# A change to a kernel

A Trainium2 kernel in raw Bass. Each change is traced through the code before it is run; then its result is given, and at the end why.

## The inputs

From the reference program:

~~~python
D_MODEL = 1024
BATCH = 1
SEQ = 512
DEPTH = 1
DEC_BATCH = 1
DEC_SEQ = 512
PAST_LEN = 128
GRID_W = 64
N_MIXERS = 3
EPS = 1e-6
NA_HEADS = 16
NA_HEAD_DIM = D_MODEL // NA_HEADS
NA_MAX_KH = 8
NA_KW = 16
POOL_WINDOWS = (2, 4, 8, 16)
POOL_GROUPS = 4
POOL_GROUP_DIM = D_MODEL // POOL_GROUPS
GLA_HEADS = 4
GLA_DK = D_MODEL // 2
GLA_DV = D_MODEL
GLA_HEAD_K = GLA_DK // GLA_HEADS
GLA_HEAD_V = GLA_DV // GLA_HEADS
GLA_GATE_RANK = 16
GLA_GATE_TAU = 16.0
GLA_CHUNK = 64
GLA_IN_WIDTH = 2 * GLA_DK + 2 * GLA_DV + 2 * GLA_GATE_RANK
N_EXPERTS = 16
EC_CAPACITY = 2
D_EXPERT = 2048
kernel_name = 'hybrid_bidir_encoder_na_pool_gla_ec'
_drawn_inputs = setup_inputs
def setup_inputs(seed: int = 0) -> dict:
    key = jax.random.key(seed)
    ks = jax.random.split(key, 24)
    n_a, n_b, n_c = _mixer_counts()
    nrm = jax.random.normal
    f32 = jnp.float32
    return {
        'x_prompt': nrm(ks[0], (BATCH, SEQ, D_MODEL), f32),
        'x_sample': nrm(ks[1], (DEC_BATCH, DEC_SEQ, D_MODEL), f32),
        'norm_mix_g': 1.0 + 0.02 * nrm(ks[2], (DEPTH, D_MODEL), f32),
        'norm_ffn_g': 1.0 + 0.02 * nrm(ks[3], (DEPTH, D_MODEL), f32),
        'final_norm_g': 1.0 + 0.02 * nrm(ks[4], (D_MODEL,), f32),
        'na_w_qkv': nrm(ks[5], (n_a, D_MODEL, 3 * D_MODEL), f32) * D_MODEL ** -0.5,
        'na_rpb': 0.02 * nrm(ks[6], (n_a, NA_HEADS, 2 * NA_MAX_KH - 1, 2 * NA_KW - 1), f32),
        'na_w_o': nrm(ks[7], (n_a, D_MODEL, D_MODEL), f32) * D_MODEL ** -0.5,
        'pool_w': nrm(ks[8], (n_b, POOL_GROUPS, POOL_GROUP_DIM, POOL_GROUP_DIM), f32) * POOL_GROUP_DIM ** -0.5,
        'pool_scale': 1.0 + 0.02 * nrm(ks[9], (n_b, D_MODEL), f32),
        'gla_w_in': nrm(ks[10], (n_c, D_MODEL, GLA_IN_WIDTH), f32) * D_MODEL ** -0.5,
        'gla_w_gate_f': nrm(ks[11], (n_c, GLA_GATE_RANK, GLA_DK), f32) * GLA_GATE_RANK ** -0.5,
        'gla_b_gate_f': 0.1 * nrm(ks[12], (n_c, GLA_DK), f32),
        'gla_w_gate_b': nrm(ks[13], (n_c, GLA_GATE_RANK, GLA_DK), f32) * GLA_GATE_RANK ** -0.5,
        'gla_b_gate_b': 0.1 * nrm(ks[14], (n_c, GLA_DK), f32),
        'gla_norm_g': 1.0 + 0.02 * nrm(ks[15], (n_c, GLA_DV), f32),
        'gla_w_o': nrm(ks[16], (n_c, GLA_DV, D_MODEL), f32) * GLA_DV ** -0.5,
        'router_w': nrm(ks[17], (DEPTH, D_MODEL, N_EXPERTS), f32) * D_MODEL ** -0.5,
        'moe_w_gate': nrm(ks[18], (DEPTH, N_EXPERTS, D_MODEL, D_EXPERT), f32) * D_MODEL ** -0.5,
        'moe_w_up': nrm(ks[19], (DEPTH, N_EXPERTS, D_MODEL, D_EXPERT), f32) * D_MODEL ** -0.5,
        'moe_w_down': nrm(ks[20], (DEPTH, N_EXPERTS, D_EXPERT, D_MODEL), f32) * D_EXPERT ** -0.5,
    }
def setup_inputs(seed=0):
    import zlib
    import numpy as np
    out = dict(_drawn_inputs(seed))
    spreads = {}
    factors = {'norm_mix_g': 5.91, 'norm_ffn_g': 3.479, 'final_norm_g': 2.87, 'na_rpb': 7.863}
    for name, (base, spread) in spreads.items():
        noise = np.random.default_rng([zlib.crc32(name.encode()), seed]).standard_normal(out[name].shape)
        drawn = base * np.exp(spread * noise) if base else spread * noise
        out[name] = __import__('jax').numpy.asarray(drawn.astype(out[name].dtype))
    for name, factor in factors.items():
        out[name] = (out[name] * factor).astype(out[name].dtype)
    return out
~~~

## The kernel

This version passes the check below. Parts that the changes do not touch are left out, as marked.

~~~python
import numpy as np
import concourse.bass as bass
from concourse import mybir
from contextlib import ExitStack
F32 = mybir.dt.float32
F32R = mybir.dt.float32r
U32 = mybir.dt.uint32
ALU = mybir.AluOpType
ACT = mybir.ActivationFunctionType
AX = mybir.AxisListType
P = 128
D = 1024
T = 512
# ... lines 14 to 20 left out
E = 16
CAP = 2 * T // E
F = 2048
EPS = 1e-6
# ... lines 25 to 36 left out
GC = GROUP * HD
RAW_SLOTS = 8
SLOTS = 4
PAIR = 2048
HALF = F // 2
BANK = 512
# ... lines 43 to 46 left out
W_JOBS = [(f"w{n}", b) for n, b in enumerate((0, 1, 5, 0, 1, 5, 0, 1))]
W_JOBS_THIRD = [(f"w{n}", b) for n, b in enumerate((5, 0, 1, 5, 0, 1, 5, 0))]
O_JOBS = [(f"o{n}", b) for n, b in enumerate((5, 0, 1, 5, 0, 1, 5, 0))]
# ... lines 50 to 64 left out
PIECES = 2 * TILES
# ... lines 66 to 88 left out
    bank = jobs[at][1]
# ... lines 90 to 92 left out
FIN_SQUARE = 1
WHOLE_PAIRS = (14, 15)
HT_AFTER = 6
QUARTER = 32
QUARTERS = P // QUARTER
PART_AT = P
LISTS = 2 * TRUNKS * E
PICK_STEPS = 3 * (CAP // 8) - 1
SCALED_TILES = (3, 6, 7, 5)
FINISHED_TILES = (0, 1, 2, 4)
# ... lines 103 to 108 stand in the diff
THIRD_KC = 4
FIRST_SPLIT = 4
TURN_BANK = 4
BIAS_MORE = 5
THIRD_BANKS = (5, 7)
FOURTH_BANKS = (0, 2)
LIST_BANKS = (4, 6)
TABLE_BANKS = (4, 6)
ROW_BANKS = (4, 6)
def encoder_kernel(nc, x, x_t, g_mix, g_ffn_col, g_ffn, g_fin, w_qkv, bias, w_o, router_w, w_gate, w_up, w_down, identity, y):
    h_dram = nc.dram_tensor("h_rows", [TRUNKS * T, D], F32).ap()
    u_dram = nc.dram_tensor("u_rows", [TRUNKS * T, D], F32).ap()
    wqkv_v = w_qkv.rearrange("(k p) n -> p k n", p=P)
    wo_v = w_o.rearrange("(k p) n -> p k n", p=P)
    with ExitStack() as ctx:
# ... lines 124 to 134 left out
        ssq = sb("ssq", [P, 28 + PIECES])
        var = sb("var", [P, 28])
        sdev = sb("sdev", [P, 28])
        rstd = sb("rstd", [P, 28])
        newt = sb("newt", [P, 3, 28])
# ... lines 140 to 144 left out
        with ExitStack() as attended:
            piece = attended.enter_context(nc.sbuf_tensor("piece", [P, D // 2], F32))
# ... lines 147 to 155 left out
        gate_w = sb("gate_w", [P, E])
# ... lines 157 to 163 left out
        xt_high, xt_rest = sb_line("xt_high", [P, D], F32R), sb_line("xt_rest", [P, D], F32R)
        ht_high, ht_rest = sb_line("ht_high", [P, D], F32R), sb_line("ht_rest", [P, D], F32R)
# ... lines 166 to 171 left out
        xh = sb_line("xh", [P, TILES, D])
        arena = sb_line("arena", [P, TILES, D])
# ... lines 174 to 212 left out
        def by_halves(buf, lo=0, hi=KC):
# ... lines 214 to 217 left out
        raws = [raw[:, j, :] for j in range(SLOTS)] + [raw_more[:, 0, :], raw_more[:, 1, :],
                                                       early[:, 0:PAIR], early[:, PAIR:2 * PAIR]]
        silu = xh[:, 1, :]
        hid = xh[:, 2, :]
        ys = xh[:, 3, :]
        whole = silu[:, 0:BANK]
# ... lines 224 to 229 left out
        last_h = v[:, :, :].rearrange("p i n -> p (i n)")
        ps = ctx.enter_context(nc.psum_tensor("ps", [P, 8 * BANK], F32))
        def bank(b, n=1):
            return ps[:, b * BANK:(b + n) * BANK]
# ... lines 234 to 236 left out
        wq_in = [sem(f"wq_in{part}") for part in range(Q_PARTS - 1)]
# ... lines 238 to 266 left out
        pair_used = sem("pair_used")
# ... lines 268 to 273 left out
        var_done = sem("var_done")
        sdev_done = sem("sdev_done")
        norm_step = sem("norm_step")
# ... lines 277 to 327 left out
        ssq_l = sem("ssq_l")
        rstd_l = sem("rstd_l")
        last_done = sem("last_done")
        h_done = sem("h_done")
        first_half_down = sem("first_half_down")
        last_step = sem("last_step")
# ... lines 334 to 340 left out
        tail_var, tail_sdev, tail_newt = tail[:, 0, :], tail[:, 1, :], tail[:, 2:5, :]
# ... lines 342 to 367 left out
        def _(sp):
# ... lines 369 to 377 left out
            def load_pair(e, i, src):
                sp.wait_ge(rest_done, SLOTS * (body_q(e, i) - RAW_SLOTS // SLOTS) + i % SLOTS + 1)
                r = i % RAW_SLOTS
                sp.dma_start(raws[r].rearrange("p (k n) -> p k n", k=src.shape[1]), src).then_inc(raw_in[r], 16)
            def load_first(i):
# ... lines 383 to 389 left out
                sp.dma_start(raws[i].rearrange("p (k n) -> p k n", k=src.shape[1]), src).then_inc(raw_in[i], 16)
# ... lines 391 to 422 left out
            def load_bias(b, g, p):
# ... lines 424 to 430 left out
                if p == 0:
                    sp.dma_start(bias_sb[:, :, :, :].rearrange("p a c k -> p a (c k)"),
                                 bias[h * P:(h + PAIRED) * P, :].rearrange("(a p) k -> p a k", p=P)).then_inc(bias_in[0], 16)
                    return
                whole, part = BIAS_MORE // 3, BIAS_MORE % 3
                sp.dma_start(bias_more[:, 0:3 * whole, :].rearrange("p c k -> p (c k)"), bias[h * P:(h + whole) * P, :]).then_inc(bias_in[1], 16)
                sp.dma_start(bias_more[:, 3 * whole:BIAS_MORE, :].rearrange("p c k -> p (c k)"),
                             bias[(h + whole) * P:(h + PAIRED) * P, 0:part * WIN]).then_inc(bias_in[1], 16)
                sp.dma_start(bias_tile(1, 1, 2), bias[(h + whole) * P:(h + PAIRED) * P, part * WIN:3 * WIN]).then_inc(bias_in[1], 16)
            def load_part(slot, part, parts, what, done):
                at, of = slice(part * PAIR // parts, (part + 1) * PAIR // parts), slice(part * KC // parts, (part + 1) * KC // parts)
                c = "qkv".index(what) * D
                sp.dma_start(raw[:, slot, at].rearrange("p (k n) -> p k n", n=GC), wqkv_v[:, of, c:c + GC]).then_inc(done, 16)
# ... lines 444 to 493 left out
            for jj in range(D_PAIRS // 2):
                sp.wait_ge(pair_used, 2 * (jj // 2 + 1))
                load_pair(0, GU_PAIRS + jj, down_rows(0, 0, jj))
            sp.wait_ge(pair_used, 4)
            load_pair(0, 10, gate_up_rows(1, 0, 0))
            load_pair(0, 11, gate_up_rows(1, 0, 1))
            sp.wait_ge(pair_used, GU_PAIRS)
# ... lines 501 to 532 left out
        def _(pool):
            def load_grow(g):
                pool.dma_start(grow[:, :], g.broadcast_to([P, D])).then_inc(grow_in, 16)
# ... lines 536 to 541 left out
            for b in range(TRUNKS):
# ... lines 543 to 546 left out
                if b + 1 < TRUNKS:
                    pool.wait_ge(s_mm, HEADS * (b + 1))
                    for n in range(2):
                        half = slice((1 - n) * KC // 2, (2 - n) * KC // 2)
                        src = x_t[D * (b + 1) + half.start * P:D * (b + 1) + half.stop * P, :]
                        pool.dma_start(xt_raw[:, half, :], src.rearrange("(k p) t -> p k t", p=P)).then_inc(next_xt_in[n], 16)
                else:
# ... lines 554 to 562 left out
                    nc.gpsimd.tensor_tensor(early_rows, early_rows, grow[0:CAP, :], ALU.mult).then_inc(early_scaled, 1)
# ... lines 564 to 583 left out
            def next_rows(e):
# ... lines 585 to 587 left out
                nc.gpsimd.tensor_tensor(xg, xg, grow[:, :], ALU.mult).then_inc(rows_scaled, 1)
            def scatter(e):
# ... lines 590 to 593 left out
                pool.indirect_dma_start(h_dram, bass.IndirectOffsetOnAxis(ap=rows[:, e:e + 1], axis=0), ys, None,
                                        compute_op=ALU.add).then_inc(scattered, 16)
# ... lines 596 to 603 left out
            load_grow(g_fin)
            pool.wait_ge(scattered, 16 * (E - 1))
            last_rows = bass.IndirectOffsetOnAxis(ap=rows[:, E - 1:E], axis=0)
            pool.indirect_dma_start(last_h, None, h_dram, last_rows).then_inc(last_in, 16)
            pool.wait_ge(grow_in, 16 * 2)
            for t in SCALED_TILES:
                pool.wait_ge(h_in[t // 2], 16)
                pool.wait_ge(ssq_f, SQUARE_ORDER.index(t) + 1)
# ... lines 612 to 618 stand in the diff
            def high(q, j):
                act.wait_ge(raw_in[j], 16 * (q + 1))
                nc.scalar.copy(w_high[:, j, :], raw[:, j, :]).then_inc(high_done, 1)
            def square(c, src, i, junk, done):
                nc.scalar.activation(junk, src[:, i, :], ACT.Square, accum_out=ssq[:, TILES * c + i:TILES * c + i + 1]).then_inc(done, 1)
            def first_root(lo):
                act.wait_ge(var_done, lo // 2 + 1)
                nc.scalar.activation(sdev[:, lo:lo + 2], var[:, lo:lo + 2], ACT.Sqrt).then_inc(sdev_done, 1)
            def root(c):
                act.wait_ge(var_done, c + 2)
                cols = slice(TILES * c, TILES * (c + 1) if c < 3 * TRUNKS else TILES * c + 1)
                into, of = (tail_sdev, tail_var) if c >= 2 * TRUNKS else (sdev, var)
                nc.scalar.activation(into[:, cols], of[:, cols], ACT.Sqrt).then_inc(sdev_done, 1)
            def exponentials(A, hh):
                act.wait_ge(nmx_done, A + hh + 1)
                for i in range(TILES):
                    nc.scalar.activation(scores[hh % 2][:, i, :], scores[hh % 2][:, i, :], ACT.Exp, bias=nmx[:, hh % 2, i:i + 1],
# ... lines 636 to 645 left out
            def copy_v(b, g, i):
                k = wait_full(act, b, g, f"v{i}")
                act.wait_ge(rstd_x, 2 + b)
                nc.scalar.activation(v_all[:, :, i, :], bank(k).rearrange("p (a n) -> p a n", a=SHARED), ACT.Copy,
                                     scale=rstd[:, TILES * b + i:TILES * b + i + 1]).then_inc(free[k], 1)
# ... lines 651 to 658 left out
            def next_high(b, g, last_job, what, of):
                if last_job is not None:
                    wait_full(act, b, g, last_job)
                n = pair_number(b, what, of)
# ... lines 663 to 668 left out
            def next_piece(n):
                if n:
                    act.wait_ge(piece_in, 16 * n)
                    nc.scalar.activation(piece[:, :], piece[:, :], ACT.Square, accum_out=ssq[:, 27 + n:28 + n]).then_inc(piece_done, 1)
                if n < PIECES:
                    if n:
                        act.wait_ge(piece_done, n)
                    act.dma_start(piece[:, :], x[T + n // 2 * P:T + (n // 2 + 1) * P, n % 2 * (D // 2):(n % 2 + 1) * (D // 2)]).then_inc(piece_in, 16)
            def split_x(n):
                act.wait_ge(next_xt_in[n], 16)
                for kc in SPLIT_ORDER[n * KC // 2:(n + 1) * KC // 2]:
                    nc.scalar.activation(ut_high[:, kc * T:(kc + 1) * T], xt_raw[:, kc, :], ACT.Copy,
                                         scale=g_col[:, kc:kc + 1]).then_inc(uth_done, 1)
            def first_high(slot, part, parts, ready, done):
                at = slice(part * PAIR // parts, (part + 1) * PAIR // parts)
# ... lines 684 to 693 left out
            def copy_h(b, i):
                act.wait_ge(rt_mm, 2 * (TILES * b + i) + 1)
                nc.scalar.copy(rt[i % 2][:, 0:BANK], bank(ROUTER_BANKS[i % 2])).then_inc(rt_act, 1)
# ... lines 697 to 699 left out
            def scale_h(b):
                act.wait_ge(rstd_done, b + 1)
                act.wait_ge(rt_used, TILES * (b + 1))
                for i in range(TILES):
                    at = TILES * (TRUNKS + b) + i
                    nc.scalar.activation(arena[:, i, :], xh[:, i, :], ACT.Copy, scale=rstd[:, at:at + 1]).then_inc(scaled, 1)
# ... lines 706 to 819 left out
            for kc in range(KC):
                if kc % 2 == 0:
                    part = kc // 2
# ... lines 823 to 826 left out
                nc.scalar.activation(ut_high[:, kc * T:(kc + 1) * T], xt_raw[:, kc, :], ACT.Copy,
                                     scale=g_col[:, kc:kc + 1]).then_inc(uth_done, 1)
# ... lines 829 to 881 left out
            def step_silu(s, used_by_gate_up, odd=0):
                act.wait_ge(pair_used, used_by_gate_up)
                if isinstance(s, int) and s == 0:
                    nc.scalar.activation(silu[CAP:P, BANK:HALF], ps[0:CAP, BANK:HALF], ACT.Silu).then_inc(silu_done, 1)
                    return
                if isinstance(s, int) and s == 1:
                    nc.scalar.activation(silu[:, BANK:HALF], bank(FOURTH_BANKS[0]), ACT.Silu).then_inc(silu_done, 1)
# ... lines 889 to 897 left out
            def hidden_high(s, odd, banks=6, used_by_down=None):
                act.wait_ge(ht_mm, s + 1)
                if used_by_down is not None:
                    act.wait_ge(pair_used, used_by_down)
                nc.scalar.copy(by_halves(ht[odd][0]), turned(banks)).then_inc(hth_done, 1)
            def result(e, used_by_down):
                act.wait_ge(pair_used, used_by_down)
                act.wait_ge(ys_free, e + 1)
                nc.scalar.activation(ys, bank(4, 2), ACT.Copy, scale=gate_w[:, bass.ds(e, 1)]).then_inc(ys_done, 1)
            def highs(e, lo, hi):
                for i in range(lo, hi):
                    q, before = (FRONT_Q + i // SLOTS, 0) if e is None else (body_q(e, i), body_turn(e, i))
                    split_first = isinstance(e, int) and e == 0 and i < GU_PAIRS
                    if not split_first:
                        act.wait_ge(pair_used, SLOTS * (q - FRONT_Q - 1) + i % SLOTS + 1)
# ... lines 913 to 940 left out
            nc.scalar.activation(silu[CAP:P, 0:BANK], ps[0:CAP, 0:BANK], ACT.Silu).then_inc(half_silu, 1)
# ... lines 942 to 990 left out
            nc.scalar.copy(xt_high[:, 0:BANK], bank(6)).then_inc(hth_done, 1)
            nc.scalar.copy(whole, bank(7)).then_inc(whole_done, 1)
            highs(E - 1, 13, 14)
            nc.scalar.preload_act_table(ACT.Sqrt)
            for t in SQUARE_ORDER[1:3]:
                h_square(t)
            root(4)
            for t in SQUARE_ORDER[3:]:
                h_square(t)
            root(5)
            def scale_tile(n):
                t = SCALED_TILES[n]
                act.wait_ge(rstd_f, t // TILES + 1)
                act.wait_ge(weighted, n + 1)
                part = h_rows[t // TILES][:, t % TILES, :]
# ... lines 1006 to 1012 stand in the diff
                scale_tile(n)
            act.wait_ge(ssq_f, FIN_TILES - 1)
# ... lines 1015 to 1021 stand in the diff
                dve.wait_ge(high_done, SLOTS * q + j + 1)
                src = homes[first] if first is not None else raws[j if r is None else r]
                nc.vector.tensor_tensor(w_rest[:, j, :], src, w_high[:, j, :].bitcast(F32), ALU.subtract).then_inc(rest_done, 1)
            def half_rest_of(q, j, half):
                at = slice(half * PAIR // 2, (half + 1) * PAIR // 2)
                dve.wait_ge(high_done, SLOTS * q + j + 1)
                return nc.vector.tensor_tensor(w_rest[:, j, at], raw[:, j, at], w_high[:, j, at].bitcast(F32), ALU.subtract)
            def first_over_rms(lo):
                cols, n = slice(lo, lo + 2), 2 * lo
                dve.wait_ge(ssq_xa, lo // 2 + 1)
                dve.wait_ge(ssq_xd, lo // 2 + 1)
                nc.vector.tensor_scalar(var[:, cols], ssq[:, cols], 1.0 / D, EPS, ALU.mult, ALU.add).then_inc(var_done, 1)
                dve.wait_ge(sdev_done, lo // 2 + 1)
                nc.vector.reciprocal(newt[:, 0, cols], sdev[:, cols]).then_inc(norm_step, 1)
                dve.wait_ge(norm_step, n + 1)
                nc.vector.tensor_tensor(newt[:, 1, cols], newt[:, 0, cols], newt[:, 0, cols], ALU.mult).then_inc(norm_step, 1)
                dve.wait_ge(norm_step, n + 2)
                nc.vector.tensor_tensor(newt[:, 2, cols], newt[:, 1, cols], var[:, cols], ALU.mult).then_inc(norm_step, 1)
                dve.wait_ge(norm_step, n + 3)
                nc.vector.tensor_scalar(newt[:, 1, cols], newt[:, 2, cols], -0.5, 1.5, ALU.mult, ALU.add).then_inc(norm_step, 1)
                dve.wait_ge(norm_step, n + 4)
                nc.vector.tensor_tensor(rstd[:, cols], newt[:, 0, cols], newt[:, 1, cols], ALU.mult).then_inc(rstd_x, 1)
            def mean_square(c):
                cols = slice(TILES * c, TILES * (c + 1) if c < 3 * TRUNKS else TILES * c + 1)
                if c < TRUNKS:
                    dve.wait_ge(piece_done, PIECES)
                    halves = ssq[:, 28:28 + PIECES].rearrange("p (i a) -> p i a", a=2)
                    nc.vector.tensor_reduce(ssq[:, cols], halves, AX.X, ALU.add).then_inc(ssq_xd, 1)
# ... lines 1050 to 1055 left out
                into = tail_var if c >= 2 * TRUNKS else var
                nc.vector.tensor_scalar(into[:, cols], ssq[:, cols], 1.0 / D, EPS, ALU.mult, ALU.add).then_inc(var_done, 1)
            def one_over_rms(c, mean_done=False):
                if not mean_done:
                    mean_square(c)
                cols = slice(TILES * c, TILES * (c + 1) if c < 3 * TRUNKS else TILES * c + 1)
                dve.wait_ge(sdev_done, c + 2)
                n = 4 * c + 4
                steps, of, root_of = (tail_newt, tail_var, tail_sdev) if c >= 2 * TRUNKS else (newt, var, sdev)
                nc.vector.reciprocal(newt[:, 0, cols], root_of[:, cols]).then_inc(norm_step, 1)
                dve.wait_ge(norm_step, n + 1)
                nc.vector.tensor_tensor(steps[:, 1, cols], newt[:, 0, cols], of[:, cols], ALU.mult).then_inc(norm_step, 1)
                dve.wait_ge(norm_step, n + 2)
                nc.vector.tensor_tensor(steps[:, 2, cols], newt[:, 0, cols], steps[:, 1, cols], ALU.mult).then_inc(norm_step, 1)
                dve.wait_ge(norm_step, n + 3)
                nc.vector.tensor_scalar(steps[:, 1, cols], steps[:, 2, cols], -0.5, 1.5, ALU.mult, ALU.add).then_inc(norm_step, 1)
                dve.wait_ge(norm_step, n + 4)
                done = (rstd_x, rstd_done, rstd_f, rstd_l)[c // TRUNKS]
                nc.vector.tensor_tensor(rstd[:, cols], newt[:, 0, cols], steps[:, 1, cols], ALU.mult).then_inc(done, 1)
                dve.wait_ge(done, c % TRUNKS + (2 if c < TRUNKS else 1))
            def normalise(c, dst, src, i, done):
                nc.vector.scalar_tensor_tensor(out=dst[:, i, :], in0=src[:, i, :], scalar=rstd[:, TILES * c + i:TILES * c + i + 1],
                                               in1=final_g, op0=ALU.mult, op1=ALU.mult).then_inc(done, 1)
            def biased(A, b, g, hh):
# ... lines 1080 to 1083 left out
                for i in range(TILES):
                    a, tile = i // HALF_TILES, HALF_TILES * half + i % HALF_TILES
                    nc.vector.tensor_tensor_reduce(out=scores[hh % 2][:, i, :], in0=bank(PAIR_BANKS[hh % 2], 2)[:, i * WIN:(i + 1) * WIN],
                                                   in1=bias_tile(p, a, KIND[tile]), scale=1.0, scalar=-3e38, op0=ALU.add,
                                                   op1=ALU.max, accum_out=mx[:, hh % 2, i:i + 1]).then_inc(max_done, 1)
                dve.wait_ge(max_done, TILES * (A + hh + 1))
                nc.vector.tensor_scalar(nmx[:, hh % 2, :], mx[:, hh % 2, :], -1.0, None, ALU.mult).then_inc(nmx_done, 1)
# ... lines 1091 to 1093 left out
            def normalise_rows(A, hh):
                s = hh % 2
                dve.wait_ge(exp_done, TILES * (A + hh + 1))
                nc.vector.reciprocal(rinv[:, s, :], psum_row[:, s, :]).then_inc(rinv_done, 1)
                dve.wait_ge(rinv_done, A + hh + 1)
                for i in range(TILES):
                    nc.vector.tensor_scalar(scores[s][:, i, :], scores[s][:, i, :], rinv[:, s, i:i + 1], None, ALU.mult).then_inc(norm_done, 1)
            def copy_k(b, g, m):
                k = wait_full(dve, b, g, f"k{m}")
                dve.wait_ge(rstd_t_done, b + 1)
                nc.vector.tensor_tensor(unsplit("k", m), bank(k), rstd_t, ALU.mult).then_inc(free[k], 1)
            def copy_q(b, g, m):
                k = wait_full(dve, b, g, f"q{m}")
                dve.wait_ge(rstd_t_done, b + 1)
                nc.vector.scalar_tensor_tensor(out=unsplit("q", m), in0=bank(k), scalar=HD ** -0.5, in1=rstd_t,
                                               op0=ALU.mult, op1=ALU.mult).then_inc(free[k], 1)
# ... lines 1110 to 1113 left out
            def add_out(b, g, what, lo, hi):
                for n in range(lo, hi):
                    k = wait_full(dve, b, g, f"{what}{n}")
                    part = xh[:, n // 2, (n % 2) * BANK:(n % 2 + 1) * BANK]
                    nc.vector.tensor_tensor(part, bank(k), part, ALU.add).then_inc(free[k], 1)
            def x_squares(i):
# ... lines 1120 to 1122 left out
                nc.vector.tensor_tensor_reduce(out=arena[:, 2, :], in0=xh[:, i, :], in1=xh[:, i, :], scale=1.0,
                                               scalar=0.0, op0=ALU.mult, op1=ALU.add, accum_out=ssq[:, i:i + 1]).then_inc(ssq_xd, 1)
            def diagonals(b):
                dve.wait_ge(rstd_x, 2 + b)
                for i in range(TILES):
                    nc.vector.tensor_scalar(diagonal[:, i * P:(i + 1) * P], ident[:, :], rstd[:, TILES * b + i:TILES * b + i + 1], None,
                                            ALU.mult).then_inc(diag_done, 1)
# ... lines 1130 to 1132 left out
            def copy_h(b, i):
                dve.wait_ge(rt_mm, 2 * (TILES * b + i) + 2)
                nc.vector.tensor_copy(rt[i % 2][:, BANK:2 * BANK], bank(ROUTER_BANKS[i % 2] + 1)).then_inc(rt_dve, 1)
# ... lines 1136 to 1139 left out
            def split_x(b, lo=0, hi=KC):
                for n in range(lo, hi):
                    dve.wait_ge(uth_done, KC * b + n + 1)
                    kc = SPLIT_ORDER[n] if b else n
                    nc.vector.scalar_tensor_tensor(out=ut_rest[:, kc * T:(kc + 1) * T], in0=xt_raw[:, kc, :],
                                                   scalar=g_col[:, kc:kc + 1], in1=ut_high[:, kc * T:(kc + 1) * T].bitcast(F32),
                                                   op0=ALU.mult, op1=ALU.subtract).then_inc(utr_done, 1)
            def copy_last_k(b, g):
                dve.wait_ge(full[K_BANK], jobs_before(b, g, K_BANK))
                k = FIRST_K_BANK if b == 0 and g == 0 else K_BANK
                nc.vector.tensor_tensor(unsplit("k", 1), bank(k), rstd_t, ALU.mult).then_inc(free[K_BANK], 1)
# ... lines 1151 to 1341 left out
            def tables(b):
                link(nc.vector.tensor_scalar(topt[:, 0, :], topi[:, :], GRID_W - 1, ROWS.bit_length() - 1, ALU.bitwise_and, ALU.logical_shift_left))
                link(nc.vector.tensor_scalar(topt[:, 1, :], topi[:, :], GRID_W.bit_length() - 1, None, ALU.logical_shift_right))
                for h in range(2):
                    lists = slice(h * n, (h + 1) * n)
                    parts = [ordered(topt[:, a, :], h) for a in range(2)]
                    nc.vector.tensor_tensor(gi[lists, :, :], *parts, ALU.add).then_inc(top_done, 1)
                    if b == 0:
                        nc.vector.tensor_copy(gv[lists, :, :], ordered(topv, h)).then_inc(top_done, 1)
            def merge(b):
# ... lines 1352 to 1358 left out
                if b:
                    nc.vector.scalar_tensor_tensor(out=first_rows_at[:, :], in0=pick[0:CAP, 2, b * E:b * E + 1], scalar=float(b * T),
                                                   in1=low_i[0:CAP, b * E:b * E + 1], op0=ALU.add, op1=ALU.add).then_inc(first_done, 1)
                    dve.wait_ge(first_asked, 1)
                on, of = slice(b * CAP, (b + 1) * CAP), slice(b * E, (b + 1) * E)
                nc.vector.scalar_tensor_tensor(out=rows[on, :], in0=pick[on, 2, of], scalar=float(b * T), in1=low_i[on, of],
                                               op0=ALU.add, op1=ALU.add).then_inc(route_done, 1)
                nc.vector.tensor_tensor(gate_w[on, :], high_v[on, of], low_v[on, of], ALU.max).then_inc(gate_done, 1)
                dve.wait_ge(gate_done, b + 1)
            dve.wait_ge(g_in, 16)
            for kc in range(KC):
                if kc % 2 == 0:
                    part = kc // 2
# ... lines 1372 to 1391 left out
            nc.vector.tensor_reduce(adder[:, :], ident[:, :].rearrange("p (j n) -> p n j", j=QUARTERS)[:, 0:E, :], AX.X, ALU.add).then_inc(rw_done, 1)
            nc.vector.memset(aff[:, :, :, :], 0.0)
            dve.wait_ge(rw_in, 16 * 2)
            nc.vector.tensor_tensor(rw[:, :, 0:E], rw[:, :, 0:E], gf_col[:, :].rearrange("p (k a) -> p k a", a=1).broadcast_to([P, KC, E]),
                                    ALU.mult).then_inc(rw_done, 1)
            for b in range(TRUNKS):
# ... lines 1398 to 1417 left out
                nc.vector.tensor_tensor(lg[:, :, :], logits, spread(rstd[:, TILES * (TRUNKS + b):TILES * (TRUNKS + b + 1)]), ALU.mult).then_inc(lg_step, 1)
# ... lines 1419 to 1423 left out
                nc.vector.tensor_reduce(lstat[:, b, 1, :], lg[:, :, :], AX.X, ALU.add).then_inc(aff_done, 1)
                dve.wait_ge(aff_done, 3 * b + 1)
                nc.vector.reciprocal(lstat[:, b, 2, :], lstat[:, b, 1, :]).then_inc(aff_done, 1)
                dve.wait_ge(aff_done, 3 * b + 2)
                nc.vector.tensor_tensor(aff[:, :, :, b * E:(b + 1) * E],
                                        lg[:, :, :].rearrange("p i (a n) -> p i a n", a=1).broadcast_to([P, TILES, 2, E]),
                                        lstat[:, b, 2, :].rearrange("p (i a n) -> p i a n", a=1, n=1).broadcast_to([P, TILES, 2, E]),
                                        ALU.mult).then_inc(aff_done, 1)
# ... lines 1432 to 1444 left out
            def step_hidden(s, odd=1):
                dve.wait_ge(silu_done, s + 1)
                if isinstance(s, int) and s == 1:
                    nc.vector.tensor_tensor(hid[:, BANK:HALF], bank(FOURTH_BANKS[1]), silu[:, BANK:HALF], ALU.mult).then_inc(hid_done, 1)
                    return
                nc.vector.tensor_tensor(acts[odd], bank(2, 2), acts[odd], ALU.mult).then_inc(hid_done, 1)
# ... lines 1451 to 1465 left out
            for n in range(2):
                dve.wait_ge(xt_mm, n + 1)
                weights = gf_col[:, n * KC // 2:(n + 1) * KC // 2].rearrange("p (k a) -> p k a", a=1).broadcast_to([P, KC // 2, CAP])
                nc.vector.tensor_tensor(by_chunk[1][:, n * KC // 2:(n + 1) * KC // 2, :],
                                        bank(ROW_BANKS[n])[:, 0:WIN].rearrange("p (k t) -> p k t", k=KC // 2), weights,
                                        ALU.mult).then_inc(first_xt_done, 1)
# ... lines 1472 to 1477 left out
            nc.vector.tensor_tensor(third_hid, bank(THIRD_BANKS[1]), third_silu, ALU.mult).then_inc(third_hid_done, 1)
# ... lines 1479 to 1484 left out
            nc.vector.tensor_tensor(hid[:, 0:BANK], bank(2), silu[:, 0:BANK], ALU.mult).then_inc(half_hid, 1)
            dve.wait_ge(pair_used, GU_PAIRS)
            dve.wait_ge(silu_done, 1)
            nc.vector.tensor_tensor(hid[:, BANK:HALF], bank(3), silu[:, BANK:HALF], ALU.mult).then_inc(hid_done, 1)
# ... lines 1489 to 1521 left out
            dve.wait_ge(pair_used, pairs_before(E - 1) + GU_PAIRS)
# ... lines 1523 to 1525 left out
            nc.vector.tensor_tensor(xt_rest[:, 0:BANK], bank(6), xt_high[:, 0:BANK].bitcast(F32), ALU.subtract).then_inc(htr_done, 1)
# ... lines 1527 to 1531 left out
                normalise(4 + t // TILES, h_rows[t // TILES], h_rows[t // TILES], t % TILES, fin_done)
            dve.wait_ge(h_in[FIN_SQUARE // 2], 16)
            at = TILES * 4 + FIN_SQUARE
            part = h_rows[0][:, FIN_SQUARE, :]
            nc.vector.tensor_tensor_reduce(out=hid, in0=part, in1=part, scale=1.0, scalar=0.0, op0=ALU.mult, op1=ALU.add,
                                           accum_out=ssq[:, at:at + 1]).then_inc(ssq_d, 1)
            one_over_rms(4)
            for t in FINISHED_TILES[:3]:
                finish(t)
# ... lines 1541 to 1568 stand in the diff
            nc.vector.tensor_scalar(tail_newt[:, 2, 24:25], tail_newt[:, 1, 24:25], -0.5, 1.5, ALU.mult, ALU.add).then_inc(norm_step, 1)
# ... lines 1570 to 1578 stand in the diff
                for part in range(3):
                    for out, lh, lr, rh, rr, start, stop in terms:
                        lhs, rhs = ((lh, rh), (lh, rr), (lr, rh))[part]
                        done = nc.tensor.matmul(out, lhs, rhs, start=start and part == 0, stop=stop and part == 2)
                return done
            def w(j, lo, n):
                return w_high[:, j, lo:lo + n], w_rest[:, j, lo:lo + n]
            def open_job(b, g, job):
                bank_, before = turn(b, g, job)
# ... lines 1588 to 1592 left out
            def project_t(b, g, job, n, lo=0, hi=KC):
# ... lines 1594 to 1602 left out
                for step in range(lo, hi):
# ... lines 1604 to 1606 left out
                    at = slice(kc * T, (kc + 1) * T)
                    last = products([(bank(at_bank), *w(slot, kc * GC + m * P, P),
                                      ut_high[:, at], ut_rest[:, at], step == 0, step == KC - 1)])
                if hi == KC:
                    last.then_inc(full[k], 1)
            def project_v(b, g, lo, n):
# ... lines 1613 to 1616 left out
                for i in (0, 1):
                    for kc in range(KC):
                        at = slice(kc * T + (lo + i) * P, kc * T + (lo + i + 1) * P)
# ... lines 1620 to 1624 left out
                for i in (0, 1):
                    for kc in range(KC):
                        at = slice(kc * T + (lo + i) * P, kc * T + (lo + i + 1) * P)
# ... lines 1628 to 1630 left out
            def project_out(b, g, what, lo, hi, n, pairs=(0, 1)):
# ... lines 1632 to 1634 left out
                for t in range(lo, hi):
                    k = open_job(b, g, f"{what}{t}") if 0 in pairs else turn(b, g, f"{what}{t}")[0]
                    i, half = t // 2, t % 2
                    for f in pairs:
                        last = products([(bank(k), high[:, f, i * P:(i + 1) * P], low[:, f, i * P:(i + 1) * P],
                                          *w(n % SLOTS, f * D + half * BANK, BANK), f == 0, f == 1)])
# ... lines 1641 to 1836 left out
            def whole_gate_up(rows_t, kc, n, gate_at, up_at, start, stop):
                lhs = rows_t[:, kc * CAP:(kc + 1) * CAP]
                if n == 2:
                    slot, cols = THIRD_SLOTS[kc // THIRD_KC], slice(kc % THIRD_KC * BANK, (kc % THIRD_KC + 1) * BANK)
# ... lines 1841 to 1844 left out
                cols = slice(k * HALF + n * BANK, k * HALF + (n + 1) * BANK)
# ... lines 1846 to 1884 left out
            def first_queries():
                q_slot = slot_of("q", 0)
                def product(m, kc, high_x, high_w):
                    at, cols = slice(kc * T, (kc + 1) * T), slice(kc * GC + m * P, kc * GC + (m + 1) * P)
                    return nc.tensor.matmul(bank((5, 1)[m]), (w_high if high_w else w_rest)[:, q_slot, cols], (ut_high if high_x else ut_rest)[:, at],
                                            start=kc == 0 and high_x and high_w, stop=kc == KC - 1 and not high_x)
                for kc in range(KC):
                    if kc % 2 == 0:
                        part = kc // 2
                        if part < Q_PARTS - 1:
                            pe.wait_ge(q_high, part + 1)
# ... lines 1896 to 1900 left out
                    if kc % 2 == 0:
                        if part < Q_PARTS - 1:
                            pe.wait_ge(q_rest, part + 1)
# ... lines 1904 to 1974 left out
            def gate_up(e, lo, *banks_free):
                for i in range(GU_PAIRS):
# ... lines 1977 to 1985 left out
                    last.then_inc(pair_used, 1)
            def down(s, h, e, lo, first=0, end=D_PAIRS, lhs=None):
                lhs = lhs or ht[h]
                pe.wait_ge(htr_done, s + 1)
                for i in range(lo + first, lo + end):
# ... lines 1991 to 1997 left out
                    last.then_inc(pair_used, 1)
            def fourth(i):
# ... lines 2000 to 2005 left out
                last.then_inc(pair_used, 1)
# ... lines 2007 to 2033 left out
            for kc in range(KC):
                if kc == KC // 2:
                    pe.wait_ge(first_xt_done, 2)
                _, last = whole_gate_up(late_xt, kc, 2, slice(0, CAP), slice(CAP, P), kc == 0, kc == KC - 1)
            last.then_inc(third_used, 1)
            for kc in range(KC):
                _, last = whole_gate_up(late_xt, kc, 0, slice(0, CAP), slice(CAP, P), kc == 0, kc == KC - 1)
            last.then_inc(first_half, 1)
            for kc in range(KC):
                gate, up = whole_gate_up(late_xt, kc, 1, slice(0, CAP), slice(CAP, P), kc == 0, kc == KC - 1)
                if kc % 2:
                    gate.then_inc(pair_used, 1)
                    up.then_inc(pair_used, 1 if kc < KC - 1 else 1 + FIRST_SPLIT)
            pe.wait_ge(xtr_done, 2)
            first_hidden_t(0, 0, BANK // P)
            fourth(4)
            first_hidden_t(0, BANK // P)
# ... lines 2051 to 2082 left out
            pe.wait_ge(ys_done, E)
            down(2 * E - 2, 0, E - 1, 8, 0, 2)
            pe.wait_ge(hid_done, 2 * E)
            for c in range(HALF // P):
                last = turn_whole(c, acts[1])
            last.then_inc(ht_mm, 1)
            down(2 * E - 2, 0, E - 1, 8, 2, 4)
            down(2 * E - 1, 1, E - 1, 12, 0, 2, lhs=(xt_high, xt_rest))
# ... lines 2091 to 2104 stand in the diff
    for i in (0, 1, 3):
        qc, kcol = QCOLS * i + q // ROWS, WIN_COL[i] + k // ROWS
        start = np.clip(qc - KW // 2, 0, GRID_W - KW)
        inside = (kcol[None] >= start[:, None]) & (kcol[None] < start[:, None] + KW)
        dr = (k % ROWS)[None] - (q % ROWS)[:, None] + KH - 1
        dc = np.where(inside, kcol[None] - qc[:, None] + KW - 1, 0)
        out.append(np.where(inside[None], rpb[:, dr, dc], np.float32(MASKED)))
    return np.ascontiguousarray(np.stack(out, 2).reshape(HEADS * P, 3 * WIN))
def kernel(x_prompt, x_sample, norm_mix_g, norm_ffn_g, final_norm_g, na_w_qkv, na_rpb, na_w_o, pool_w, pool_scale,
# ... lines 2114 to 2117 left out
    by_column = lambda a: np.asarray(a).reshape(ROWS, GRID_W, D).transpose(1, 0, 2).reshape(T, D)
    by_row = lambda a: np.ascontiguousarray(a.reshape(GRID_W, ROWS, D).transpose(1, 0, 2).reshape(1, T, D))
    arrays = {
# ... lines 2121 to 2124 left out
        "g_ffn": np.asarray(norm_ffn_g).reshape(1, D),
        "g_fin": np.asarray(final_norm_g).reshape(1, D),
        "w_qkv": np.asarray(na_w_qkv)[0],
        "bias": bias_layout(np.asarray(na_rpb)[0]),
        "w_o": np.asarray(na_w_o)[0],
        "router_w": np.asarray(router_w)[0],
        "w_gate": np.asarray(moe_w_gate).reshape(E * D, F),
        "w_up": np.asarray(moe_w_up).reshape(E * D, F),
        "w_down": np.asarray(moe_w_down).reshape(E * F, D),
# ... lines 2134 to 2137 left out
    y = nc.dram_tensor("y", (TRUNKS * T, D), F32, kind="ExternalOutput").ap()
# ... lines 2139 to 2141 left out
~~~

## The check

Each version is built for the chip and then run in the instruction-level simulator with its race detector on. The run must end, and the outputs must be finite and agree with the reference within bounds. A version can fail by a data race, a semaphore race, a deadlock, NaN or inf, wrong values, a read of memory that it has not written, or a refusal by the build. The simulator fills memory that was never written with NaN and refuses most reads of bytes that still belong to an earlier tile. The race detector takes semaphore waits and drains, with what follows from them, as order. Queue order serves between TensorE's matmuls and transposes, except in the row-tile case below; on another engine it does not order a compute instruction's write after an earlier compute instruction's read, whatever the distance. It also counts as data races, when nothing orders them, two engines on one PSUM bank and 32-partition quadrant, reads included; two matmuls from different row tiles of one tiling mode into one bank and quadrant; and two Pool instructions in which different Q7 cores both read or both write the same 16 partitions, the cores being counted from each operand's start partition. A wait on an engine's compute instruction covers its earlier compute instructions. Most reads of SBUF or PSUM bytes last written under another tensor's name are refused, padding included.

## Change 1, to the kernel above

~~~diff
--- before.py
+++ after.py
@@ -103,6 +103,9 @@
 STORE_ORDER = (0, 1, 2, 3, 6, 4, 7, 5)
 SQUARE_ORDER = (0, 2, 3, 6, 7, 5, 4)
 TAIL_BANK = 2
+LAST_BANK = 3
+LAST_PIECES = ((0, 512), (512, 768), (768, 1024))
+LAST_SCALED = 640
 LAST_BEST = (2 + PICK_STEPS + 2 + 4) + 2 + PICK_STEPS - 1
 EARLY_BANK = 1
 THIRD_SLOTS = (2, 3)
@@ -612,7 +615,7 @@
                 part = h_rows[t // TILES][:, t % TILES, :]
                 nc.gpsimd.tensor_tensor(part, part, grow[:, :], ALU.mult).then_inc(weighted, 1)
             pool.wait_ge(y_out, 16 * FIN_TILES)
-            pool.wait_ge(last_done, 1)
+            pool.wait_ge(last_done, 2)
             pool.indirect_dma_start(y, last_rows, last_h, None).then_inc(y_last, 16)
         @block.scalar
         def _(act):
@@ -1006,7 +1009,7 @@
                 at = TILES * 4 + t
                 nc.scalar.activation(part, part, ACT.Copy, scale=rstd[:, at:at + 1]).then_inc(fin_act, 1)
             def square_last(n):
-                cols = slice(n * BANK, (n + 1) * BANK)
+                cols = slice(*LAST_PIECES[n])
                 act.wait_ge(h_done, n + 1)
                 nc.scalar.activation(xg[:, cols], last_h[:, cols], ACT.Square, accum_out=ssq[:, 24 + n:25 + n]).then_inc(ssq_l, 1)
             for n in range(3):
@@ -1015,7 +1018,13 @@
             square_last(0)
             scale_tile(3)
             square_last(1)
-            root(6)
+            square_last(2)
+            act.wait_ge(var_done, 8)
+            act.wait_ge(ssq_l, 3)
+            nc.scalar.activation(tail_sdev[:, 24:25], ssq[:, 26:27], ACT.Sqrt, scale=1.0 / D, bias=newt[:, 2, 24:25]).then_inc(sdev_done, 1)
+            act.wait_ge(rstd_l, 1)
+            act.wait_ge(last_step, 5)
+            nc.scalar.activation(last_h[:, LAST_SCALED:D], hid[:, LAST_SCALED:D], ACT.Copy, scale=rstd[:, 24:25]).then_inc(last_done, 1)
         @block.vector
         def _(dve):
             def rest(q, j, r=None, first=None):
@@ -1541,28 +1550,38 @@
             one_over_rms(5)
             finish(FINISHED_TILES[3])
             dve.wait_ge(last_in, 16)
-            def add_last(n):
-                cols = slice(n * BANK, (n + 1) * BANK)
-                nc.vector.scalar_tensor_tensor(out=last_h[:, cols], in0=bank(4, 2)[:, cols], scalar=gate_w[:, E - 1:E], in1=last_h[:, cols],
+            def add_last(of, lo, hi):
+                nc.vector.scalar_tensor_tensor(out=last_h[:, lo:hi], in0=of, scalar=gate_w[:, E - 1:E], in1=last_h[:, lo:hi],
                                                op0=ALU.mult, op1=ALU.add).then_inc(h_done, 1)
             def weight_last(n):
-                cols = slice(n * BANK, (n + 1) * BANK)
+                cols = slice(*LAST_PIECES[n])
                 dve.wait_ge(h_done, n + 1)
                 nc.vector.tensor_tensor(hid[:, cols], last_h[:, cols], final_g[:, cols], ALU.mult).then_inc(last_step, 1)
+            part = newt[:, 1, 24:25]
+            mean = newt[:, 2, 24:25]
             dve.wait_ge(first_half_down, 1)
-            add_last(0)
+            add_last(bank(4), 0, BANK)
             weight_last(0)
             dve.wait_ge(ssq_l, 1)
-            nc.vector.tensor_scalar(tail_newt[:, 0, 24:25], ssq[:, 24:25], EPS * D, None, ALU.add).then_inc(last_step, 1)
+            nc.vector.tensor_scalar(part, ssq[:, 24:25], EPS * D, None, ALU.add).then_inc(last_step, 1)
+            dve.wait_ge(first_half_down, 2)
+            add_last(bank(5), BANK, D)
+            weight_last(1)
+            lo, hi = LAST_PIECES[2]
             dve.wait_ge(pair_used, pairs_before(E - 1) + GU_PAIRS + 2 * D_PAIRS)
-            add_last(1)
-            weight_last(1)
-            dve.wait_ge(last_step, 2)
+            dve.wait_ge(h_done, 2)
+            add_last(bank(LAST_BANK)[:, 0:hi - lo], lo, hi)
             dve.wait_ge(ssq_l, 2)
-            nc.vector.tensor_scalar(tail_var[:, 24:25], ssq[:, 25:26], tail_newt[:, 0, 24:25], 1.0 / D, ALU.add, ALU.mult).then_inc(var_done, 1)
+            dve.wait_ge(last_step, 3)
+            nc.vector.tensor_scalar(mean, ssq[:, 25:26], part, 1.0 / D, ALU.add, ALU.mult).then_inc(var_done, 1)
+            weight_last(2)
+            dve.wait_ge(ssq_l, 3)
+            dve.wait_ge(var_done, 8)
+            nc.vector.tensor_scalar(tail_var[:, 24:25], ssq[:, 26:27], 1.0 / D, mean, ALU.mult, ALU.add).then_inc(last_step, 1)
             dve.wait_ge(sdev_done, 8)
             nc.vector.reciprocal(newt[:, 0, 24:25], tail_sdev[:, 24:25]).then_inc(norm_step, 1)
             dve.wait_ge(norm_step, 29)
+            dve.wait_ge(last_step, 5)
             nc.vector.scalar_tensor_tensor(out=tail_newt[:, 1, 24:25], in0=newt[:, 0, 24:25], scalar=tail_var[:, 24:25], in1=newt[:, 0, 24:25],
                                            op0=ALU.mult, op1=ALU.mult).then_inc(norm_step, 1)
             dve.wait_ge(norm_step, 30)
@@ -1570,9 +1589,8 @@
             dve.wait_ge(norm_step, 31)
             nc.vector.tensor_tensor(rstd[:, 24:25], newt[:, 0, 24:25], tail_newt[:, 2, 24:25], ALU.mult).then_inc(rstd_l, 1)
             dve.wait_ge(rstd_l, 1)
-            dve.wait_ge(last_step, 3)
-            dve.wait_ge(ssq_l, 2)
-            nc.vector.tensor_scalar(last_h, hid, rstd[:, 24:25], None, ALU.mult).then_inc(last_done, 1)
+            dve.wait_ge(ssq_l, 3)
+            nc.vector.tensor_scalar(last_h[:, 0:LAST_SCALED], hid[:, 0:LAST_SCALED], rstd[:, 24:25], None, ALU.mult).then_inc(last_done, 1)
         @block.tensor
         def _(pe):
             def products(terms):
@@ -2091,14 +2109,18 @@
             pe.wait_ge(whole_done, 1)
             for i in WHOLE_PAIRS:
                 pe.wait_ge(raw_in[i % RAW_SLOTS], 16 * body_turn(E - 1, i))
-            for n in range(2):
+            for n, (lo, hi) in enumerate(LAST_PIECES):
+                out = (bank(4), bank(5)[:, 0:hi - lo], bank(LAST_BANK)[:, 0:hi - lo])[n]
                 for i in WHOLE_PAIRS:
                     r = i % RAW_SLOTS
                     for k in range(2):
                         c = 2 * (i - 12) + k
-                        last = nc.tensor.matmul(bank(4 + n), whole[:, (c - 4) * P:(c - 3) * P],
-                                                raws[r][:, k * D + n * BANK:k * D + (n + 1) * BANK], start=False, stop=c == 7)
-                last.then_inc((first_half_down, pair_used)[n], 1 if n == 0 else len(WHOLE_PAIRS))
+                        last = nc.tensor.matmul(out, whole[:, (c - 4) * P:(c - 3) * P], raws[r][:, k * D + lo:k * D + hi],
+                                                start=n == 2 and c == 4, stop=c == 7)
+                if n < 2:
+                    last.then_inc(first_half_down, 1)
+                else:
+                    last.then_inc(pair_used, len(WHOLE_PAIRS))
 def bias_layout(rpb):
     q, k = np.arange(P), np.arange(WIN)
     out = []
~~~

### Trace

1. The diff, in order.
- Constants: `LAST_BANK = 3`, `LAST_PIECES` (0–512, 512–768, 768–1024), `LAST_SCALED = 640`.
- Pool: the wait on `last_done` before the final scatter rises from 1 to 2.
- ACT `square_last`: columns come from `LAST_PIECES`, filling `ssq` columns 24, 25, 26.
- ACT tail: a third square, a direct Sqrt replacing `root(6)`, and a scaled copy of columns 640–1023 of `hid` into `last_h`.
- DVE tail: three adds (banks 4, 5, 3), `part` and `mean` in `newt`, new waits on `last_step`, `h_done`, `ssq_l`, `var_done`.
- DVE end: the final multiply covers columns 0–639.
- PE: three pieces into banks 4, 5 and 3; `first_half_down` is raised twice, and `pair_used` after the third piece.

2. PE values. `WHOLE_PAIRS` gives i = 14 (c = 4, 5) and i = 15 (c = 6, 7). For n = 0, output is bank 4 and operand columns are k*1024 to k*1024+512. For n = 1, output is bank 5 columns 0–255, operand columns k*1024+512 to k*1024+768. For n = 2, output is bank 3 columns 0–255, operand columns up to 1024+1024 = 2048, exactly `PAIR`. Widths match: 512, 256, 256.
Does output column range 768–1023 lose the earlier pairs' sum? The code issues `down` for pairs before 14 into the old accumulation, which `start=False` continued in banks 4 and 5. Columns 768–1023 therefore have a partial sum in bank 5 columns 256–511, and the four `whole` products land in bank 3. DVE does `add_last(bank(5), BANK, D)`, which takes all 512 columns of bank 5, then `add_last(bank(LAST_BANK)[:, 0:hi - lo], lo, hi)`. Both parts are multiplied by the same `gate_w` and added once. The arithmetic is whole.

3. Flags. Bank 3 uses `start=n == 2 and c == 4`, true for one matmul only; c = 5, 6, 7 accumulate. That start clears bits in bank 3 alone, since the Trainium skill's PSUM page confines the zero region to the output's 2 KiB bank. Bank 5's open sums keep their bits. Columns 256–511 of bank 5 no longer get a `stop` matmul; the same page says that on hardware `last_mm` has no effect and a synchronised read of a partial sum is allowed. The read waits `first_half_down` 2, raised by a PE instruction later than all those writes, and matmuls complete in program order.

4. Is bank 3 still being read by another engine when PE reuses it? The last reader in the expert body is `step_hidden`, `nc.vector.tensor_tensor(acts[odd], bank(2, 2), acts[odd], ...)`, raising `hid_done`. PE executes `pe.wait_ge(hid_done, 2 * E)` before turning the last half, well ahead of the pieces. The printed tail evacuations on ACT and DVE use banks 6 and 7. `TAIL_BANK` is 2, a different bank. Some tail lines (DVE 1523–1525 and 1527–1531, PE 2051–2082) are left out and are not guessed at; nothing printed touches bank 3 later.

5. Bank collisions in the pieces. DVE reads bank 4 after `first_half_down` 1, while PE is in bank 5. It reads bank 5 after value 2, while PE is in bank 3. It reads bank 3 after the `pair_used` total, raised by the last matmul with `len(WHOLE_PAIRS)`, the same amount as before. No two engines share a bank.

6. `last_h` through the adds. `h_done` is 1 after columns 0–511, 2 after 512–1023, 3 after the second add to 768–1023. `square_last(0)` waits 1, `square_last(1)` waits 2 and reads 512–767, `square_last(2)` waits 3 and reads 768–1023. Could the third add overwrite what the second square reads? Its range starts at 768, so the two are disjoint. The add's own read after write is preceded by `dve.wait_ge(h_done, 2)`. `weight_last(1)` reads 512–767 only, and `weight_last(2)` waits 3.

7. `last_step` count: `weight_last(0)` 1, `part` 2, `weight_last(1)` 3, `weight_last(2)` 4, `tail_var` 5. All increments are DVE's in order. `mean` reads `part` after a wait for 3, which includes 2. `tail_var` is read as a scalar after the wait for 5.

8. Variance chain. `part` = s0 + EPS*D; `mean` = (s1 + part)/D, raising `var_done` to 8, the value `root(6)` formerly waited for (6 + 2). ACT computes sqrt(s2/D + mean) after `var_done` 8 and `ssq_l` 3; DVE computes `tail_var` as the same expression after both. The one Sqrt raises `sdev_done` to 8, as `root(6)` did. Then `norm_step` 29, 30, 31 keep their numbers.
Are the new cells free? `newt` is [P, 3, 28]; `one_over_rms(4)` and `(5)` touch columns 16–23 of row 0 there and send other steps to `tail_newt`. Column 24 of rows 1 and 2 has no other printed writer. `ssq` column 26 lies below the `next_piece` columns, which start at 28. `hid` and `xg` are split into disjoint ranges. All of it is written before being read.

9. Operand legality. Pointer scalars `part`, `mean`, `rstd` and the ACT bias are [P, 1] fp32 in SBUF. Each DVE add has one PSUM tensor input. An ACT Copy with a pointer scale is an existing form. The rebinding of `part` in the DVE function follows the earlier `part = h_rows[0]...`; later calls do not use it as a free name.

10. Final writes. ACT overwrites `last_h` 640–1023. Earlier readers there: its own squares, closed by `act.wait_ge(ssq_l, 3)`; DVE's adds and weights, closed by `act.wait_ge(last_step, 5)`, which covers `weight_last(2)` at 4 and everything before. `hid` is ready by the same wait, and `rstd` by `rstd_l` 1. DVE overwrites 0–639: ACT's squares of 512–767 are closed by `ssq_l` 3, its own weights by `last_step` 5. The removed waits on `last_step` 3 and `ssq_l` 2 are therefore replaced by stronger ones. The two ranges meet at 640 without overlap.

11. Could `last_done` be met wrongly? Two engines raise it once each, and the only printed waiter asks for 2, so both must have finished before the scatter reads `last_h`.

12. Circular waits. ACT's Sqrt needs `mean`, which needs `ssq_l` 2, already issued before `square_last(2)`. `square_last(2)` needs `h_done` 3, which needs PE, earlier DVE work and `ssq_l` 1, raised by ACT's earlier `square_last(0)`. ACT's copy needs `rstd_l`, which needs the Sqrt. The chain runs forward.

13. The riskiest access is the reuse of bank 3, closed by `pe.wait_ge(hid_done, 2 * E)`; next is the ACT overwrite of `last_h`, closed by `last_step` 5 and `ssq_l` 3. No fault stands on the printed lines, with a small doubt left to the omitted tail lines. The forecast is a pass.

Verdict before the run: it passes the check (chance of passing: 86 in 100).

### Result

The version failed with a data race.

~~~text
PsumBankConflict: PSUM bank conflict (core 0): DVE WRITE(ps) and the earlier Activation WRITE(ps) both use PSUM bank 2, partitions 0-31, and nothing orders them: the earlier instruction is Activation instruction #833 and engine DVE is only synchronized with Activation instructions through #832.
Prior Instruction I-1960 : ACT Activation wait:S[ssq_l]>=3 out=[dt.float32@ps_set+1080:[[4096, 128], [1, 1]]] in=[dt.float32@ssq_set+26:[[36, 128], [1, 1]], dt.float32@newt_set+80:[[84, 128], [1, 1]], 0.0009765625, 0] func=ActivationFunctionType.Sqrt  update:S[sdev_done]++1
Current Instruction I-3614 : DVE TensorScalarPtr wait:S[var_done]>=8 out=[dt.float32@ps_set+1048:[[4096, 128], [1, 1]]] in=[dt.float32@ssq_set+26:[[36, 128], [1, 1]], 0.0009765625, dt.float32@newt_set+80:[[84, 128], [1, 1]]] op0=AluOpType.mult reverse0=False op1=AluOpType.add reverse1=False apply_transpose=False is_tensor_scalar_addr=False is_scalar_tensor_tensor=False is_tensor_tensor_scan=False negate_second_output=False  update:S[last_step]++1
~~~

## Trying a fix

The message names PSUM bank 2: DVE I-3614 writes `ps` offset 1048 and Activation I-1960 writes 1080, both inside floats 1024 to 1535. These are `tail_var[:, 24:25]` and `tail_sdev[:, 24:25]`. The Sqrt waits for `var_done` 8 and `ssq_l` 3; the DVE write waits for the same two, so nothing orders the pair, and `ssq_l` 3 covers ACT only through #832, while the Sqrt is #833. Formerly the `tail_var` write itself raised `var_done` before `root(6)`. Change 1 moved that signal to `mean` and left the `tail_var` line beside the Sqrt. A repair must order the two or take one out of the bank. Waiting for `sdev_done` 8 first would also do, but would give up the independence the change sought. Column 24 of `var` lies in SBUF, and no printed line uses it.

~~~diff
--- before.py
+++ after.py
@@ -1578,10 +1578,10 @@
             dve.wait_ge(ssq_l, 3)
             dve.wait_ge(var_done, 8)
-            nc.vector.tensor_scalar(tail_var[:, 24:25], ssq[:, 26:27], 1.0 / D, mean, ALU.mult, ALU.add).then_inc(last_step, 1)
+            nc.vector.tensor_scalar(var[:, 24:25], ssq[:, 26:27], 1.0 / D, mean, ALU.mult, ALU.add).then_inc(last_step, 1)
             dve.wait_ge(sdev_done, 8)
             nc.vector.reciprocal(newt[:, 0, 24:25], tail_sdev[:, 24:25]).then_inc(norm_step, 1)
             dve.wait_ge(norm_step, 29)
             dve.wait_ge(last_step, 5)
-            nc.vector.scalar_tensor_tensor(out=tail_newt[:, 1, 24:25], in0=newt[:, 0, 24:25], scalar=tail_var[:, 24:25], in1=newt[:, 0, 24:25],
+            nc.vector.scalar_tensor_tensor(out=tail_newt[:, 1, 24:25], in0=newt[:, 0, 24:25], scalar=var[:, 24:25], in1=newt[:, 0, 24:25],
                                            op0=ALU.mult, op1=ALU.mult).then_inc(norm_step, 1)
             dve.wait_ge(norm_step, 30)
~~~

Beside the Sqrt, DVE now writes only SBUF. Its next uses of bank 2, the read of `tail_sdev` and the writes of `tail_newt`, follow `sdev_done` 8. No semaphore count or buffer size changes, and `last_step` 5 still precedes the scalar read. The values are the same fp32 expression. What remains is an omitted line that uses `var` column 24, or a later fault that this one hid; both look unlikely. Chance of passing: 90 in 100.

The patched version passed the check.

The run confirms that, with `var[:, 24:25]` as destination, the check finds no fault in this tail, including the bank 3 pieces and the doubled `last_done`; the patched version was not run on a chip. The patch cures the fault, because DVE no longer writes PSUM beside the Sqrt. It adds no wait and gives up no part of the change. The printed tail shows no second place to mend.

## Why change 1 failed

The rule that decides the case is in the check's text and in the Trainium skill's PSUM page: two engines on one PSUM bank and quadrant need an order between them, even where their columns are distinct. The page reports measured `PSUM_COLLISION` errors and mostly dropped writes for such pairs.

Before the change the bank was handed over in turn: DVE wrote `tail_var`, that write raised `var_done`, `root(6)` waited for it, and DVE came back to the bank only after `sdev_done`. On a chip the two writes could raise that error and lose data if they coincide; this was not run there.

The trace in hindsight. Step 5 was too narrow: "No two engines share a bank", true of the pieces, was concluded after following only banks 4, 5 and 3. Step 8 walked past the fault. It noted that ACT computes the Sqrt "after `var_done` 8 and `ssq_l` 3" and that DVE computes `tail_var` "after both", which is exactly the unordered pair, but never named `tail_sdev` as the Sqrt's output and asked neither which bank the two outputs lie in nor what orders the two writes. Step 9 checked the inputs of these instructions and not where their outputs live.

The printed code gave the clue: `tail_var, tail_sdev, tail_newt = tail[:, 0, :], tail[:, 1, :], tail[:, 2:5, :]` is one tensor, and step 4 itself named `TAIL_BANK` as 2 before setting it aside. The line that places `tail` is left out; the message's two offsets put it in bank 2. Asking what orders the two writes would have shown `dve.wait_ge(sdev_done, 8)` standing after DVE's write, not before. Step 13 then ranked the bank 3 reuse as the riskiest access, and its "No fault stands on the printed lines" was wrong: the two unordered writes are both printed.

To carry over. When a change lets two engines start from the same semaphore values where one used to wait for the other, find the PSUM bank and quadrants of every small operand too, and where they meet look for an order between the two instructions, even if their columns differ.
